# A change to a kernel

A Trainium2 kernel in Tile. Each change is traced through the code before it is run; then its result is given, and at the end why.

## The inputs

From the reference program:

~~~python
D_MODEL = 1024
BATCH = 1
SEQ = 512
DEPTH = 2
DEC_BATCH = 1
DEC_SEQ = 256
PAST_LEN = 128
N_EVEN = (DEPTH + 1) // 2
N_ODD = DEPTH // 2
HY_WIDTH = D_MODEL // 2
HY_SHORT = 3
HY_EMB = 33
HY_BANDS = (HY_EMB - 1) // 2
HY_FILT = 64
HY_INNER = 2
HY_MAX_DECAY = math.log(1e-2) / 0.3
HY_MIN_DECAY = math.log(1e-2) / 1.5
MLA_HEADS = 8
MLA_NOPE = 64
MLA_ROPE = 32
MLA_V = 64
MLA_Q_RANK = 384
MLA_KV_RANK = 256
ROPE_THETA = 10000.0
Q_BLOCK = 128
EVEN_IN = 3 * HY_WIDTH + MLA_Q_RANK + MLA_KV_RANK + MLA_ROPE
EVEN_MIX = HY_WIDTH + MLA_HEADS * MLA_V
CF_WIDTH = D_MODEL // 2
CF_KERNEL = 31
POOL_WIDTH = D_MODEL // 2
POOL_WINDOWS = (2, 4, 8, 16)
POOL_GROUP = POOL_WIDTH // len(POOL_WINDOWS)
ODD_IN = 2 * CF_WIDTH + POOL_WIDTH
ODD_MIX = CF_WIDTH + POOL_WIDTH
D_FF = 4 * D_MODEL
DN_ALPHA = (2 * DEPTH) ** 0.25
DN_BETA = (8 * DEPTH) ** -0.25
LN_EPS = 1e-5
RMS_EPS = 1e-6
kernel_name = 'hyena_mla_conformer_pool_deepnorm_encoder'
_first_inputs = setup_inputs
~~~

The reference program's inputs, by name, type and shape:

~~~text
x_prompt: float32 [1, 512, 1024]
x_sample: float32 [1, 256, 1024]
ev_w_in: float32 [1, 1024, 2208]
hy_conv_w: float32 [1, 3, 1536]
hy_conv_b: float32 [1, 1536]
hy_filt_w1: float32 [1, 33, 64]
hy_filt_b1: float32 [1, 64]
hy_filt_w_inner: float32 [1, 2, 64, 64]
hy_filt_b_inner: float32 [1, 2, 64]
hy_filt_freq: float32 [1, 64]
hy_filt_w_out: float32 [1, 64, 1024]
hy_skip: float32 [1, 512]
mla_q_norm: float32 [1, 384]
mla_w_uq: float32 [1, 384, 768]
mla_kv_norm: float32 [1, 256]
mla_w_ukv: float32 [1, 256, 1024]
ev_w_out: float32 [1, 1024, 1024]
od_w_in: float32 [1, 1024, 1536]
od_b_in: float32 [1, 1536]
cf_dw_w: float32 [1, 31, 512]
cf_dw_b: float32 [1, 512]
cf_ln_g: float32 [1, 512]
cf_ln_b: float32 [1, 512]
pool_w: float32 [1, 4, 128, 128]
pool_scale: float32 [1, 512]
od_w_out: float32 [1, 1024, 1024]
od_b_out: float32 [1, 1024]
ln1_g: float32 [2, 1024]
ln1_b: float32 [2, 1024]
mlp_w1: float32 [2, 1024, 4096]
mlp_w2: float32 [2, 4096, 1024]
ln2_g: float32 [2, 1024]
ln2_b: float32 [2, 1024]
~~~

## The kernel

This version passes the check below. Parts that the changes do not touch are left out, as marked.

~~~python
import math
from contextlib import ExitStack
import numpy as np
import concourse.bass as bass
import concourse.tile as tile
from concourse import mybir
from concourse.masks import make_identity
F32 = mybir.dt.float32
F32R = mybir.dt.float32r
AF = mybir.ActivationFunctionType
ALU = mybir.AluOpType
AX = mybir.AxisListType
P = 128
D = 1024
KD = D // P
LP, LS = 512, 256
T = LP + LS
NT = T // P
SEQS = ((0, LP), (LP, LS))
FF = 4096
ALPHA = float(4.0 ** 0.25)
LN_EPS = 1e-5
RMS_EPS = 1e-6
QSCALE = float(96 ** -0.5)
CK = 31
PADC = CK // 2
WINS = (2, 4, 8, 16)
TWO_PI = 2.0 * math.pi
RC1 = 6.28125
RC2 = float(np.float32(TWO_PI - RC1))
RMAGIC = 12582912.0
LAG = 3
FOI = 1
AHEAD = 4
NZ = 16
RB = 5
SB = 1
SQB = 3
OW = 'pdpdppdp'
PW = "dddd"
FT = 'hhhhhdhdhhhdhhdhhdhhhhhd'
WM = 'pddddd'
WH = 'ddppdpddppdd'
GC = '000000100000'
QW = 'pd'
YL = 'ddddpddpdddd'
PM = 'dpdpdpdpdpdpdpdpdpdpdpppdpdpdpdpdpdp'
ZL = "dddddd"
S1 = "sv fn fa ck cq"
S2 = "x0 tp zc0 zc1"
ORDER = "C0 C1 C2 P3 C3 P2 P1 P0"
NV = ((20, 20, 22, 23), (23, 23, 23, 23))
NA = ((12, 12, 12, 12), (40, 40, 40, 40))
GRP = ((0, 384), (384, 384))
C_CW, C_CB, C_QN, C_KN, C_FI = 0, 36, 48, 51, 53
C_BI, C_DW, C_DB, C_CG, C_CBB, C_PS = 57, 69, 193, 197, 201, 205
NCOL = 209
def _feature_units(w):
    k, m = w.shape
    return w.reshape(k // P, P, m // P, P).transpose(2, 1, 0, 3)
def _moving_units(w):
    k, n = w.shape
    return w.reshape(k // 256, 2, P, n // 512, 512).transpose(3, 0, 2, 1, 4)
def _cols(v):
    v = np.asarray(v)
    return v.reshape(-1, P).T
def _constants():
    f = np.float32
    out = {}
    feats = np.zeros((P, T), f)
    decay = np.zeros((8, P, 512), f)
    dl = np.abs(np.linspace(math.log(1e-2) / 1.5, math.log(1e-2) / 0.3, 512)).astype(f)
    bands = np.linspace(1e-4, 15, 16).astype(f)[None, :]
    n = 0
    for s, (off, L) in enumerate(SEQS):
        t = np.linspace(0.0, 1.0, L).astype(f)[:, None]
        ang = (f(TWO_PI) * np.arange(L, dtype=f)[:, None] / f(L)).astype(f)
        a = (bands * ang).astype(f).astype(np.float64)
        fe = np.concatenate([t, np.cos(a), -np.sin(a)], 1).astype(f)
        feats[:33, off : off + L] = fe.T
        dec = (np.exp((-t * dl).astype(f).astype(np.float64)) / L).astype(f)
        for e in range(2):
            for j in range(L // 256):
                decay[n] = dec[e::2][128 * j : 128 * j + 128]
                n += 1
        decay[6 + s] = dec[0::2][:128]
        decay[6 + s, 0] = 0.0
        h = L // 2
        k = np.arange(h)[None, :]
        nj = h // P
        fw, inv = [], []
        for e in range(2):
            tt = (2 * np.arange(h) + e)[:, None]
            th = np.pi * ((2 * k + 1) * tt % (4 * L)) / (2 * L)
            for fn in (np.cos, np.sin):
                m = fn(th).astype(f)
                fw.append(m.reshape(nj, P, h).transpose(1, 0, 2))
                inv.append(np.ascontiguousarray(m.T).reshape(nj, P, h).transpose(1, 0, 2))
        out[f"mat{s}"] = np.stack(fw + inv[:2], 1).reshape(P, 3, 2 * nj * h)
    out["feats"] = feats
    out["decay"] = decay
    invf = (1.0 / (f(10000.0) ** (np.arange(0, 32, 2, dtype=f) / f(32)))).astype(f)
    tab = np.ones((3, P, T), f)
    for off, L in SEQS:
        a = (np.arange(L, dtype=f)[:, None] * invf[None, :]).astype(f).astype(np.float64)
        c, sn = np.cos(a).T.astype(f), np.sin(a).T.astype(f)
        blk = np.concatenate([c, c, -sn, sn], 0)
        tab[0, 64:, off : off + L] = blk
        tab[1, :64, off : off + L] = blk
        tab[2, :64, off : off + L] = blk
    out["ropetab"] = tab
    sel = np.zeros((P, P), f)
    for p in range(64):
        sel[p, p % 32 :: 32] = 1.0
    out["sel"] = sel
    rc = np.zeros((4, T), f)
    for g, w in enumerate(WINS):
        for off, L in SEQS:
            pos = np.arange(L)
            st, en = np.clip(pos - w // 2, 0, L), np.clip(pos + w // 2, 0, L)
            rc[g, off : off + L] = 1.0 / (en - st).astype(f)
    out["rcount"] = rc
    return out
def _layout(i):
    g = {k: np.asarray(v) for k, v in i.items()}
    out = _constants()
    x = np.concatenate([g["x_prompt"][0], g["x_sample"][0]], 0)
    out["xtok"] = x.reshape(NT, P, D)
    out["xT"] = x.T.reshape(KD, P, T)
    w = g["ev_w_in"][0]
    out["w_hy"] = _feature_units(w[:, :1536])
    kr = w[:, 2176:]
    kr = np.concatenate([kr, kr[:, 16:], kr[:, :16], np.zeros((D, 64), w.dtype)], 1)
    out["w_mla"] = _feature_units(np.concatenate([w[:, 1536:2176], kr], 1))
    wq = g["mla_w_uq"][0].reshape(384, 8, 96)
    nope, x1, x2 = wq[:, :, :64], wq[:, :, 64:80], wq[:, :, 80:]
    heads = []
    for h in range(8):
        rp = [x1[:, h], x2[:, h], x2[:, h], x1[:, h]]
        heads.append(np.concatenate([nope[:, h]] + rp if h % 2 == 0 else rp + [nope[:, h]], 1))
    wq = np.stack(heads, 1).reshape(3, P, 4, 2, P)
    wq = wq.transpose(2, 1, 3, 0, 4).reshape(4, P, 768)
    wkv = g["mla_w_ukv"][0].reshape(2, P, 8, 128)
    wk = wkv[:, :, :, :64].reshape(2, P, 4, P).transpose(2, 1, 0, 3).reshape(4, P, 256)
    out["w_qk"] = np.concatenate([wq, wk], 2)
    out["w_v"] = wkv[:, :, :, 64:].reshape(2, P, 512).transpose(1, 0, 2).reshape(P, 1024)
    out["w_eo"] = _moving_units(g["ev_w_out"][0])
    w = _feature_units(g["od_w_in"][0])
    order = [0, 4, 1, 5, 2, 6, 3, 7, 8, 9, 10, 11]
    out["w_oi"] = w[order]
    out["w_pool"] = g["pool_w"][0].transpose(1, 0, 2).reshape(P, 512)
    out["w_oo"] = _moving_units(g["od_w_out"][0])
    for l in range(2):
        out[f"w1_{l}"] = _feature_units(g["mlp_w1"][l])
        out[f"w2_{l}"] = _moving_units(g["mlp_w2"][l])
    cols = [
        np.concatenate([_cols(g["hy_conv_w"][0][j]) for j in range(3)], 1),
        _cols(g["hy_conv_b"][0]),
        _cols(g["mla_q_norm"][0]),
        _cols(g["mla_kv_norm"][0]),
        np.concatenate([np.stack([g["hy_filt_b1"][0], *g["hy_filt_b_inner"][0], g["hy_filt_freq"][0]])] * 2, 1).T,
        _cols(g["od_b_in"][0])[:, order],
        g["cf_dw_w"][0].T.reshape(4, P, CK).transpose(1, 0, 2).reshape(P, 4 * CK),
        _cols(g["cf_dw_b"][0]),
        _cols(g["cf_ln_g"][0]),
        _cols(g["cf_ln_b"][0]),
        _cols(g["pool_scale"][0]),
    ]
    out["cols"] = np.concatenate(cols, 1)
    rows = []
    for l in range(2):
        rows += [g["ln1_g"][l], g["ln1_b"][l], g["ln2_g"][l], g["ln2_b"][l]]
    out["rows"] = np.stack(rows + [g["od_b_out"][0]])
    out["skip"] = g["hy_skip"]
    fw = np.zeros((P, 3, P), out["cols"].dtype)
    fw[:33, 0, :64] = g["hy_filt_w1"][0]
    fw[:64, 1, :64] = g["hy_filt_w_inner"][0][0]
    fw[:64, 2, :64] = fw[:64, 2, 64:] = g["hy_filt_w_inner"][0][1]
    out["filt_w"] = fw
    out["filt_o"] = np.concatenate([g["hy_filt_w_out"][0]] * 2, 0)
    return {k: np.ascontiguousarray(v) for k, v in out.items()}
class _Encoder:
    def __init__(self, tc, d, outs):
        self.tc, self.nc, self.d, self.outs = tc, tc.nc, d, outs
        self.n = self.nw = 0
        self.nraw = {}
    def pool(self, name, bufs=1, side=None, space=None, reuse="tile"):
        kw = {}
        if side:
            kw["side"] = side
        if space is not None:
            kw["space"] = space
        if space != bass.MemoryType.DRAM:
            kw["reuse_waits"] = reuse
        return self.tc.tile_pool(name=name, bufs=bufs, **kw)
    def t(self, pool, shape, tag, dt=F32, bufs=None):
        self.n += 1
        kw = {} if bufs is None else {"bufs": bufs}
        return pool.tile(shape, dt, tag=tag, name=f"{tag}_{self.n}", **kw)
    def bank(self, use):
        tags = use if self.paired else {"a": "as", "b": "bo"}[use]
        return self.t(self.psum, [P, 512], tags[self.turn(use) % len(tags)], bufs=2)
    def bank2(self, tag):
        return self.t(self.psum, [P, 512], tag, bufs=2)
    def turn(self, use):
        self.turns[use] = self.turns.get(use, 0) + 1
        return self.turns[use]
    def hi(self, dst, src, eng="act"):
        if eng == "act":
            self.nc.scalar.activation(dst, src, AF.Copy)
        elif eng == "pool":
            self.nc.gpsimd.tensor_copy(dst, src)
        else:
            self.nc.vector.tensor_copy(dst, src)
    def lo(self, dst, src, hi, eng="dve"):
        e = self.nc.vector if eng == "dve" else self.nc.gpsimd
        e.tensor_tensor(out=dst, in0=src, in1=hi.bitcast(F32), op=ALU.subtract)
    def split(self, h, l, src, he="act", le="dve"):
        self.hi(h, src, he)
        self.lo(l, src, h, le)
    def ring(self):
        self.nw += 1
        return self.rings[self.nw % len(self.rings)]
    def raw(self, pool):
        return self.t(pool, [P, 1024], "raw", bufs=self.nraw[pool])
    def weights(self, src, n=1024, le="dve"):
        with self.tc.high_priority():
            pool = self.ring()
            raw = self.raw(pool)
            self.nc.sync.dma_start(raw[:, :n], src)
            h = self.t(pool, [P, 1024], "wh", F32R)
            l = self.t(pool, [P, 1024], "wl", F32R)
            self.split(h[:, :n], l[:, :n], raw[:, :n], le=le)
        return h, l
    def mm3(self, out, a, b, start, stop):
        mm = self.nc.tensor.matmul
        mm(out, a[0], b[0], start=start, stop=False)
        mm(out, a[0], b[1], start=False, stop=False)
        mm(out, a[1], b[0], start=False, stop=stop)
    def col(self, c):
        c -= self.col0
        return self.cols[:, c : c + 1]
    def load_cols(self, pool, a, b):
        self.col0 = a
        self.cols = self.t(pool, [P, b - a], "cols")
        self.nc.sync.dma_start(self.cols, self.d["cols"][:, a:b])
    def feature_tile(self, out, wu, x, off, n):
        wh, wl = (w.rearrange("p (k m) -> p k m", k=KD) for w in wu)
        for k in range(KD):
            xs = [q[:, k % 4, off : off + n] for q in x[k // 4]]
            self.mm3(out, (wh[:, k], wl[:, k]), xs, k == 0, k == KD - 1)
    def quads(self, pool, tag="quad"):
        return [
            tuple(self.t(pool, [P, 4, T], tag, F32R) for _ in range(2)) for _ in range(2)
        ]
# ... lines 256 to 284 left out
    def setup(self):
        nc, cp = self.nc, self.cp
        self.ident = self.t(cp, [P, P], "ident")
        make_identity(nc, self.ident)
        self.load_cols(cp, 0, C_BI)
        self.ones = self.t(cp, [P, P], "ones", F32R)
        nc.scalar.activation(self.ones, self.ident, AF.Copy, scale=0.0, bias=1.0)
    def ln_rows(self, pool, r):
        rows = [self.t(pool, [P, D], f"row{j}") for j in range(2)]
        for j, v in enumerate(rows):
            self.nc.sync.dma_start(v, self.d["rows"][r + j : r + j + 1, :].to_broadcast([P, D]))
        return rows
    def newton(self, out, var, tmp, eng):
        nc = self.nc
        eng.tensor_tensor(out=tmp, in0=out, in1=out, op=ALU.mult)
        nc.vector.tensor_tensor(out=tmp, in0=tmp, in1=var, op=ALU.mult)
        nc.vector.tensor_scalar(out=tmp, in0=tmp, scalar1=-0.5, scalar2=1.5, op0=ALU.mult, op1=ALU.add)
        nc.vector.tensor_tensor(out=out, in0=out, in1=tmp, op=ALU.mult)
    def rstd(self, mv, st):
        nc = self.nc
        n = mv.shape[1] // 4
        for i in range(n):
            nc.vector.bn_aggr(mv[:, 2 * i : 2 * i + 2], st[i])
        v = mv[:, : 2 * n].rearrange("p (n c) -> p n c", c=2)[:, :, 1]
        r, t = mv[:, 2 * n : 3 * n], mv[:, 3 * n :]
        nc.vector.tensor_scalar(out=v, in0=v, scalar1=LN_EPS, scalar2=None, op0=ALU.add)
        nc.scalar.activation(r, v, AF.Sqrt)
        nc.vector.reciprocal(r, r)
        if n == 1:
            nc.vector.scalar_tensor_tensor(out=t, in0=r, scalar=v, in1=r, op0=ALU.mult, op1=ALU.mult)
        else:
            nc.vector.tensor_tensor(out=t, in0=r, in1=v, op=ALU.mult)
            nc.vector.tensor_tensor(out=t, in0=t, in1=r, op=ALU.mult)
        nc.vector.tensor_scalar(out=t, in0=t, scalar1=-0.5, scalar2=1.5, op0=ALU.mult, op1=ALU.add)
        nc.vector.tensor_tensor(out=r, in0=r, in1=t, op=ALU.mult)
    def stats(self, t, pool):
        nc = self.nc
        st = self.t(pool, [P, 2, 6], "st", bufs=2)
        mv = self.t(pool, [P, 4], "mv", bufs=4)
        for c in range(2):
            nc.vector.bn_stats(st[:, c], self.acc[t][:, c * 512 : c * 512 + 512])
        self.rstd(mv, [st])
        return mv
    def layer_norm(self, t, rows, pool, xq, bank):
        nc = self.nc
        acc, mv = self.acc[t], self.stats(t, pool)
        (g, b), mean, r, nb = rows, mv[:, 0:1], mv[:, 2:3], mv[:, 3:4]
        halves = [slice(h * 512, h * 512 + 512) for h in range(2)]
        fast = halves if FT[6 * self.site + t] == "d" else halves[1:]
        for sl in fast:
            nc.vector.scalar_tensor_tensor(
                out=acc[:, sl], in0=acc[:, sl], scalar=mean, in1=g[:, sl], op0=ALU.subtract, op1=ALU.mult
            )
        if len(fast) == 1:
            nc.vector.tensor_scalar(out=nb, in0=mean, scalar1=r, scalar2=-1.0, op0=ALU.mult, op1=ALU.mult)
            v = acc[:, halves[0]]
            nc.scalar.activation(v, v, AF.Identity, bias=nb, scale=r)
            nc.gpsimd.tensor_tensor(out=v, in0=v, in1=g[:, halves[0]], op=ALU.mult)
            nc.gpsimd.tensor_tensor(out=v, in0=v, in1=b[:, halves[0]], op=ALU.add)
        for sl in fast:
            nc.vector.scalar_tensor_tensor(
                out=acc[:, sl], in0=acc[:, sl], scalar=r, in1=b[:, sl], op0=ALU.mult, op1=ALU.add
            )
        if xq is None:
            for sl in halves:
                nc.sync.dma_start(self.outs[t][:, sl], acc[:, sl])
        if xq is None:
            return
        for h in (1, 0):
            ps = self.bank(bank)
            for j in range(4):
                k = 4 * h + j
                nc.tensor.transpose(ps[:, j * P : j * P + P], acc[:, k * P : k * P + P], self.ident)
            src = ps.rearrange("p (j t) -> p j t", j=4)
            self.split(xq[h][0][:, :, t * P : t * P + P], xq[h][1][:, :, t * P : t * P + P], src)
    def proj_part(self, ps, mix, t, ws, kps, first, last):
        for i, kp in enumerate(kps):
            for j in range(2):
                k = 2 * kp + j
                a = [q[:, k % 4, t * P : t * P + P] for q in mix[k // 4]]
                b = [w[:, j * 512 : j * 512 + 512] for w in ws[kp]]
                self.mm3(ps, a, b, first and i + j == 0, last and i == len(kps) - 1 and j == 1)
    def proj_add(self, ps, t, c):
        av = self.acc[t][:, c * 512 : c * 512 + 512]
        self.nc.vector.scalar_tensor_tensor(out=av, in0=av, scalar=ALPHA, in1=ps, op0=ALU.mult, op1=ALU.add)
    def proj_weights(self, name, c, kps):
        return {kp: self.weights(self.d[name][c, kp]) for kp in kps}
    def out_proj_even(self, mix, xp, lp):
        self.site = 0
        nc = self.nc
        xq = self.quads(xp)
        for c in range(2):
            ws = self.proj_weights("w_eo", c, range(4))
            for t in range(NT):
                nc.sync.dma_start(self.acc[t][:, c * 512 : c * 512 + 512], self.d["xtok"][t][:, c * 512 : c * 512 + 512])
            if c == 1:
                rows = self.ln_rows(lp, 0)
            for t in range(NT):
                ps = self.bank("b")
                self.proj_part(ps, mix, t, ws, range(4), True, True)
                self.proj_add(ps, t, c)
                if c == 1 and t >= LAG:
                    self.layer_norm(t - LAG, rows, lp, xq, "b")
        for t in range(NT - LAG, NT):
            self.layer_norm(t, rows, lp, xq, "b")
        return xq
    def out_proj_odd(self, odd, xp, lp):
        self.site = 2
        mix, ws, pss, norm = odd
        xq = self.quads(xp)
        rows = self.ln_rows(lp, 4)
        for t, ps in enumerate(pss):
            self.proj_part(ps, mix, t, ws, (0, 1), False, True)
            self.proj_add(ps, t, 0)
        ws = self.proj_weights("w_oo", 1, (2, 3, 0, 1))
        done = []
        def full(t, c):
            ps = self.bank("b")
            self.proj_part(ps, mix, t, ws, (2, 3, 0, 1), True, True)
            self.proj_add(ps, t, c)
        for t in range(4):
            full(t, 1)
            if t >= LAG:
                self.layer_norm(t - LAG, rows, lp, xq, "b")
        norm(1)
        nx = [(4, 1), (5, 1), (4, 0), (5, 0)]
        for i, (t, c) in enumerate(nx):
            if i == 2:
                ws = self.proj_weights("w_oo", 0, (2, 3, 0, 1))
            full(t, c)
            u = 4 - LAG + i
            if u < 4:
                self.layer_norm(u, rows, lp, xq, "b")
        for t in (4, 5):
            self.layer_norm(t, rows, lp, xq, "b")
        return xq
    def mlp(self, l, x, row, xp):
        nc = self.nc
        w1, w2 = self.d[f"w1_{l}"], self.d[f"w2_{l}"]
        self.site = 1 + 2 * l
        H = T // 2
        add, sub = ALU.add, ALU.subtract
        with self.pool("ml") as mp:
            def raw_tile():
                return self.t(mp, [P, 1024], "mraw", bufs=RB)
            def up(ms):
                sq, wus = {}, {}
                for off, n in GRP:
                    for m in ms:
                        if m not in sq:
                            wus[m] = self.weights(w1[m])
                            sq[m] = self.t(mp, [P, T], "sq", bufs=SQB)
                        ps = self.bank2("a")
                        self.feature_tile(ps[:, :n], wus[m], x, off, n)
                        nc.scalar.activation(sq[m][:, off : off + n], ps[:, :n], AF.Relu)
                for m in ms:
                    nc.scalar.activation(sq[m], sq[m], AF.Square)
                return [sq[m] for m in ms]
            def halves(tag, src, n=T):
                v = [self.t(mp, [P, n], tag + q, F32R, bufs=2) for q in "hl"]
                self.split(*v, src)
                return [[q[:, i : i + H] for q in v] for i in range(0, n, H)]
            def tt(o, a, b, op):
                nc.gpsimd.tensor_tensor(out=o, in0=a, in1=b, op=op)
            def operands(a, b):
                o = {}
                s = self.t(mp, [P, T], "s", bufs=SB)
                tt(s[:, :H], a[:, H:], b[:, H:], add)
                tt(s[:, H:], s[:, :H], a[:, :H], sub)
                tt(a[:, H:], a[:, :H], a[:, H:], sub)
                o["A11"], o["S3"] = halves("oa", a)
                o["S1"], o["S2"] = halves("os", s)
                o["A12"], o["A22"] = halves("ob", b)
                tt(b[:, :H], b[:, :H], s[:, H:], sub)
                (o["S4"],) = halves("o4", b[:, :H], H)
                return o
            def moving(e):
                def load(c, h):
                    with self.tc.high_priority():
                        v = raw_tile()
                        nc.sync.dma_start(v, w2[c, 2 * e + h])
                    return v
                def cut(v):
                    with self.tc.high_priority():
                        pool = self.ring()
                        w = [self.t(pool, [P, 1024], q, F32R) for q in ("wh", "wl")]
                        self.split(*w, v)
                    return w
                b11, b12, b22, b21 = load(0, 0), load(1, 0), load(1, 1), load(0, 1)
                yield cut(b11)
                with self.tc.high_priority():
                    tt(b11, b12, b11, sub)
                    t2 = raw_tile()
                    tt(t2, b22, b11, sub)
                yield cut(t2)
                yield cut(b21)
                with self.tc.high_priority():
                    tt(b12, b22, b12, sub)
                yield cut(b12)
                yield cut(b11)
                with self.tc.high_priority():
                    tt(b21, b21, t2, sub)
                yield cut(b21)
                yield cut(b22)
            def accumulate(t, c, v, eng="dve"):
                av = self.acc[t][:, c * 512 : c * 512 + 512]
                (nc.vector if eng == "dve" else nc.gpsimd).tensor_tensor(out=av, in0=av, in1=v, op=ALU.add)
            def products(e, ops):
                w = moving(e)
                u = [self.t(mp, [P, 512], f"u{j}") for j in range(3)]
                def product(name):
                    b, pss = next(w), [self.bank2(g) for g in "sbo"]
                    for j, ps in enumerate(pss):
                        for kt in range(2):
                            self.mm3(
                                ps,
                                [q[:, j * P : j * P + P] for q in ops[kt][name]],
                                [v[:, kt * 512 : kt * 512 + 512] for v in b],
                                kt == 0, kt == 1,
                            )
                    return pss
                def into(r, c, pss, eng="dve"):
                    for j, v in enumerate(pss):
                        accumulate(3 * r + j, c, v, eng)
                def partial(pss):
                    for v, ps in zip(u, pss):
                        nc.vector.tensor_tensor(out=v, in0=v, in1=ps, op=ALU.add)
                if e == 0:
                    for t in range(NT):
                        nc.gpsimd.tensor_scalar(
                            out=self.acc[t], in0=self.acc[t], scalar1=ALPHA, scalar2=None, op0=ALU.mult
                        )
                for v, ps in zip(u, product("A11")):
                    nc.scalar.activation(v, ps, AF.Copy)
                into(0, 0, u, "pool")
                partial(product("S2"))
                into(0, 1, u, "pool")
                yield
                into(0, 0, product("A12"))
                partial(product("S3"))
                into(1, 0, u, "pool")
                into(1, 1, u, "pool")
                yield
                pss = product("S1")
                into(0, 1, pss)
                into(1, 1, pss)
                into(1, 0, product("A22"))
                yield
                into(0, 1, product("S4"))
                yield
            NE = FF // (4 * P)
            tiles = [(4 * e, 4 * e + 2, 4 * e + 1, 4 * e + 3) for e in range(NE)]
            ops = []
            for i in (0, 2):
                ops.append(operands(*up(tiles[0][i : i + 2])))
            for e in range(NE - 1):
                down = products(e, ops)
                ops, hid = [], {}
                for i, m in enumerate(tiles[e + 1]):
                    (sq,) = up((m,))
                    if e == NE - 2:
                        hid[m] = [q for q in zip(*halves("oa" if i < 2 else "ob", sq))]
                    elif i % 2:
                        ops.append(operands(prev, sq))
                    prev = sq
                    next(down)
            if xp:
                xq = self.quads(xp)
            else:
                xq = None
            rows = [raw_tile() for _ in range(2)]
            for j, v in enumerate(rows):
                nc.sync.dma_start(v, self.d["rows"][row + j : row + j + 1, :].to_broadcast([P, D]))
            e = NE - 1
            ws = [[self.weights(w2[c, 2 * e + j]) for j in range(2)] for c in range(2)]
            for t in range(NT):
                for c in range(2):
                    ps = self.bank("b")
                    for k in range(4):
                        a = [q[t // 3][:, t % 3 * P : t % 3 * P + P] for q in hid[4 * e + k]]
                        b = [w[:, (k % 2) * 512 : (k % 2) * 512 + 512] for w in ws[c][k // 2]]
                        self.mm3(ps, a, b, k == 0, k == 3)
                    accumulate(t, c, ps)
                self.layer_norm(t, rows, mp, xq, "a")
            return xq
    def even_mixer(self, mx):
        nc, d = self.nc, self.d
        x = self.quads(mx)
        self.spill = [self.t(self.dr, [P, 6, T], f"spill{q}") for q in "hl"]
        with self.pool("eb") as eb:
            self.h3 = self.t(eb, [P, T], "f3", F32R)
            for kt in range(3):
                for q in range(4):
                    self.t(eb, [P, 512], f"g{kt}{q}")
            with self.pool("s1") as sp:
                wu = self.weights(d["w_mla"][5])
                with self.tc.high_priority():
                    self.load_x(x, eb)
                self.mla_in(x, eb, sp, wu, self.filter_net(eb, sp))
            with self.pool("s2") as sp:
                for tag in S2.split():
                    if tag == "x0":
                        self.x0 = [self.t(sp, [P, T], f"x0{c}") for c in range(4)]
                    elif tag == "tp":
                        self.tmp(sp)
                    else:
                        self.t(sp, [P, 512 if tag == "zc0" else 256], tag, bufs={"zc0": 8, "zc1": 4}[tag])
                gates = self.hyena_in(x, eb, sp, self.filter_freq(eb, sp))
                mix = self.quads(mx)
                self.hyena_freq(eb, sp, mix[0], gates)
        with self.pool("at") as ap:
            self.paired = True
            self.attention(ap, mix[1])
            self.paired = False
        return mix
    def tmp(self, sp):
        return self.t(sp, [P, 512], "tp", bufs=5)
    def buf(self, pool, dt=F32):
        return self.t(pool, [P, 512], "zy", dt, bufs=NZ)
    def load_x(self, x, eb):
        for k in range(KD):
            st = self.buf(eb)
            ld = self.nc.sync.dma_start(st, self.d["xT"][k, :, :LP])
            if k == AHEAD:
                self.ahead = ld
            self.split(x[k // 4][0][:, k % 4, :LP], x[k // 4][1][:, k % 4, :LP], st)
        for k in range(0, KD, 2):
            st = self.buf(eb).rearrange("p (k t) -> p k t", k=2)
            self.nc.sync.dma_start(st, self.d["xT"][k : k + 2, :, LP:].rearrange("k p t -> p k t"))
            h, l = (q[:, k % 4 : k % 4 + 2, LP:] for q in x[k // 4])
            self.split(h, l, st)
    def filter_net(self, gp, sp):
        nc, d = self.nc, self.d
        self.mats = [None, None]
        h = [self.buf(gp)[:, :n] for off, n in SEQS]
        for v, (off, n) in zip(h, SEQS):
            nc.sync.dma_start(v, d["feats"][:, off : off + n])
        fw = self.buf(gp)[:, : 3 * P].rearrange("p (i m) -> p i m", i=3)
        nc.sync.dma_start(fw, d["filt_w"])
        fb = self.t(sp, [P, 3], "fb")
        freq = self.col(C_FI + 3)
        nc.vector.tensor_scalar(out=fb, in0=self.cols[:, C_FI : C_FI + 3], scalar1=freq, scalar2=None, op0=ALU.mult)
        for i in range(3):
            arg = self.t(sp, [P, T], "fa", bufs=2)
            for v, (off, n) in zip(h, SEQS):
                ps = self.bank("b")
                nc.tensor.matmul(ps[:, :n], fw[:, i], v, start=True, stop=True)
                nc.scalar.activation(arg[:, off : off + n], ps[:, :n], AF.Identity, bias=fb[:, i : i + 1], scale=freq)
            n = self.t(sp, [P, T], "fn", bufs=1)
            nc.vector.tensor_scalar(out=n, in0=arg, scalar1=1.0 / TWO_PI, scalar2=RMAGIC, op0=ALU.mult, op1=ALU.add)
            nc.vector.tensor_scalar(out=n, in0=n, scalar1=RMAGIC, scalar2=None, op0=ALU.subtract)
            nc.vector.scalar_tensor_tensor(out=arg, in0=n, scalar=-RC1, in1=arg, op0=ALU.mult, op1=ALU.add)
            nc.vector.scalar_tensor_tensor(out=arg, in0=n, scalar=-RC2, in1=arg, op0=ALU.mult, op1=ALU.add)
            nc.vector.tensor_scalar(out=arg, in0=arg, scalar1=-3.1415925, scalar2=3.1415925, op0=ALU.max, op1=ALU.min)
            if i < 2:
                h = [self.buf(gp)[:, :n] for off, n in SEQS]
            for v, (off, n) in zip(h, SEQS):
                a = arg[:, off : off + n]
                if i < 2:
                    nc.scalar.activation(v, a, AF.Sin)
                    continue
                nc.scalar.activation(a, a, AF.Sin)
                v = self.h3[:, off : off + n].rearrange("p (e t) -> p e t", e=2)
                a = a.rearrange("p (t e) -> p e t", e=2)
                self.hi(v, a)
                self.lo(v[64:], a[64:], v[64:])
            if i == FOI:
                self.dec = {}
                for n, j in enumerate((0, 6, 1, 2, 3)):
                    self.dec[j] = self.decay(gp, j, f"g{n // 4}{n % 4}")
                self.fo = [[self.t(gp, [P, 512], f"g2{2 * c + q}", F32R) for q in range(2)] for c in range(2)]
                for c, v in enumerate(self.fo):
                    raw = self.buf(gp)
                    nc.sync.dma_start(raw, d["filt_o"][:, c * 512 : c * 512 + 512])
                    self.split(*v, raw)
            yield
    def decay(self, pool, j, tag=None):
        if not tag and j in self.dec:
            return self.dec[j]
        v = self.t(pool, [P, 512], tag) if tag else self.tmp(pool)
        self.nc.sync.dma_start(v, self.d["decay"][j])
        return v
    def matrix(self, pool, s, e, src, sp):
        L = SEQS[s][1]
        nj = L // 256
        n = nj * L // 2
        m = [self.t(pool, [P, 2, n], f"m{s}{e}{q}", F32R) for q in "hl"]
        for f in range(2):
            raw = self.tmp(sp)[:, :n]
            self.nc.sync.dma_start(raw, self.d[f"mat{s}"][:, src, f * n : f * n + n])
            self.split(m[0][:, f], m[1][:, f], raw, "act", "pool")
        return [v.rearrange("p f (j k) -> p f j k", j=nj) for v in m]
    def filter_freq(self, gp, sp):
# ... lines 678 to 681 left out
        for s, (off, L) in enumerate(SEQS):
# ... lines 683 to 686 left out
            for e in range(2):
                for j in range(nj):
# ... lines 689 to 695 left out
                    for q in range(2):
# ... lines 697 to 701 left out
                        kk.append(kv)
                    for name, op, dst in (("s", ALU.add, hs), ("d", ALU.subtract, hd)):
                        v = self.tmp(sp)
                        nc.gpsimd.tensor_tensor(out=v, in0=kk[0], in1=kk[1], op=op)
                        if name == "s" and e == 0 and j == 0:
                            nc.vector.scalar_tensor_tensor(
                                out=v[0:1, :], in0=sk, scalar=1.0 / L, in1=v[0:1, :], op0=ALU.mult, op1=ALU.add
                            )
                        hh, hl = (self.buf(gp, F32R) for _ in range(2))
# ... lines 711 to 719 left out
    def freq(self, s, kt, c_in, s_in, out, sp):
# ... lines 721 to 723 left out
        for f, src in ((0, c_in), (1, s_in)):
# ... lines 725 to 734 left out
            lo_, mi_ = out(2 * f), out(2 * f + 1)
            nc.vector.tensor_tensor(out=lo_, in0=pss[0], in1=odd, op=ALU.add)
            if f == 0:
                nc.vector.tensor_tensor(out=mi_, in0=pss[0], in1=odd, op=ALU.subtract)
# ... lines 739 to 742 left out
    def mla_in(self, x, eb, sp, wu, side):
# ... lines 744 to 748 left out
        def save(i, v):
            h = self.t(sp, [P, T], "sv", bufs=2)
            self.split(h.bitcast(F32R), v.bitcast(F32R), v)
            for q in range(2):
                nc.sync.dma_start(self.spill[q][:, i], (h, v)[q])
        def squares(ss, sq, first, last):
            with self.tc.high_priority():
                for ps, (off, n) in zip(ss, SEQS):
                    for q in range(2):
                        nc.tensor.matmul(
                            ps[:, :n], self.ones, sq[q][:, off : off + n],
                            start=first and q == 0, stop=last and q == 1,
                        )
        def finish(cf, c0, i0, cnt, ss):
            rs = self.t(sp, [P, T], "fn")
            var = self.t(sp, [P, T], "fa", bufs=2)
            for ps, (off, n) in zip(ss, SEQS):
                nc.vector.tensor_scalar(
                    out=var[:, off : off + n], in0=ps[:, :n], scalar1=1.0 / (cnt * P), scalar2=RMS_EPS,
                    op0=ALU.mult, op1=ALU.add,
                )
            nc.scalar.activation(rs, var, AF.Ln)
            nc.scalar.activation(rs, rs, AF.Exp, scale=-0.5)
            self.newton(rs, var, self.t(sp, [P, T], "fa", bufs=2), nc.gpsimd)
            for i in range(cnt):
                nc.vector.scalar_tensor_tensor(
# ... lines 775 to 793 left out
        def rope_key():
            ko = [self.t(sp, [P, T], "sqh", F32R, bufs=2), self.t(sp, [P, T], "sql", F32R, bufs=2)]
            for off, n in SEQS:
                ps = self.bank("a")
                nc.tensor.matmul(ps[:, :n], sel, kh[:, off : off + n], start=True, stop=False)
                nc.tensor.matmul(ps[:, :n], sel, kl[:, off : off + n], start=False, stop=True)
                self.split(*(v[:, off : off + n] for v in ko), ps[:, :n])
            for q in range(2):
                nc.sync.dma_start(self.spill[q][:, 5], ko[q].bitcast(F32))
        for c0, i0, cnt, tag in groups:
            cf = [self.t(sp, [P, T], tag, bufs=cnt) for i in range(cnt)]
            ss = [self.bank("b") for _ in SEQS]
            for i in range(cnt):
# ... lines 807 to 822 left out
                sq = self.t(sp, [P, T], "sq")
                nc.gpsimd.tensor_tensor(out=sq, in0=cf[i], in1=cf[i], op=ALU.mult)
                self.lo(sl, sq, sh)
                late.append((ss, (sh, sl), i == 0, i == cnt - 1))
# ... lines 827 to 829 left out
    def hyena_in(self, x, eb, sp, side):
# ... lines 831 to 833 left out
        def unit(m, dst):
            wu = self.weights(d["w_hy"][m], le="pool" if WH[m] == "p" else "dve")
            w = [self.col(C_CW + 12 * j + m) for j in range(3)]
            for s, (off, n) in enumerate(SEQS):
# ... lines 838 to 841 left out
                nc.vector.scalar_tensor_tensor(
                    out=v[:, 1:n], in0=ps[:, : n - 1], scalar=w[0], in1=v[:, 1:n], op0=ALU.mult, op1=ALU.add
                )
                if GC[m] == "1":
                    c3 = self.t(sp, [P, 512], "zc0", bufs=8)[:, : n - 1]
                    nc.scalar.activation(c3, ps[:, 1:n], AF.Copy, scale=w[2])
                    nc.gpsimd.tensor_tensor(out=v[:, : n - 1], in0=v[:, : n - 1], in1=c3, op=ALU.add)
                    continue
                nc.vector.scalar_tensor_tensor(
                    out=v[:, : n - 1], in0=ps[:, 1:n], scalar=w[2], in1=v[:, : n - 1], op0=ALU.mult, op1=ALU.add
                )
        def gates():
            for c in range(4):
                unit(c, [self.x0[c][:, off : off + n] for off, n in SEQS])
                yield
        for c in range(4):
# ... lines 858 to 866 left out
            for s in range(2):
                zc = conv[s][1]
                nc.gpsimd.tensor_tensor(out=zc, in0=zc, in1=conv[s][2], op=ALU.mult)
                z[c].append(zc)
        for _ in side:
# ... lines 872 to 886 left out
    def hyena_freq(self, gp, sp, mix, gates):
        nc, d = self.nc, self.d
        tt = lambda e, o, a, b, op: e.tensor_tensor(out=o, in0=a, in1=b, op=op)
        V, G_ = nc.vector, nc.gpsimd
        Y, first = [{}, {}], []
        for s, (off, L) in enumerate(SEQS):
            for kt in range(L // 256):
# ... lines 894 to 899 left out
                for a, b, g, q in ((zr, sr, gr, br), (zm, sm, gm, bm)):
                    p1 = self.tmp(sp)
                    p2 = self.tmp(sp)
                    E = [V if c == "d" else G_ for c in PM[12 * u + 6 * len(yy) :][:6]]
                    tt(E[0], p1, a, g, ALU.mult)
                    tt(E[1], p2, b, q, ALU.mult)
                    tt(E[2], p1, p1, p2, ALU.subtract)
                    tt(E[3], a, a, q, ALU.mult)
                    tt(E[4], b, b, g, ALU.mult)
                    tt(E[5], a, a, b, ALU.add)
                    yy.append((p1, a, b))
                (ya, wa, t1), (yb, wb, t2) = yy
                outs = []
                for o, a, b, op in (
                    (t1, ya, yb, ALU.add), (t2, wa, wb, ALU.subtract),
                    (gr, ya, yb, ALU.subtract), (gm, wa, wb, ALU.add),
                ):
                    tt(V, o, a, b, op)
                    yh, yl = (self.buf(gp, F32R) for _ in range(2))
                    self.split(yh, yl, o, "act", "pool" if YL[4 * u + len(outs)] == "p" else "dve")
# ... lines 920 to 942 left out
    def attention(self, ap, mix):
        nc, d = self.nc, self.d
        cn = [self.t(ap, [P, 5, T], f"cn{q}", F32R) for q in "hl"]
        K = [[[self.t(ap, [P, T], f"K{r}{i}{q}", F32R) for q in "hl"] for i in range(2)] for r in range(2)]
# ... lines 947 to 951 left out
        for r in range(2):
            tb = self.t(ap, [P, T], f"tab{r}")
            nc.sync.dma_start(tb, d["ropetab"][r])
            tab.append(tb)
            for kk, (a, b) in zip(K[r], ((64, 128), (0, 64))):
                for q in range(2):
                    nc.sync.dma_start(kk[q][a:b].bitcast(F32), self.spill[q][a:b, 5])
        w = {}
        def prep(hd):
            p, o = hd // 2, hd % 2
            if o == 0:
                w[p] = self.weights(d["w_qk"][p], le="pool" if p or QW[0] == "p" else "dve")
                wk = [v[:, 768:].rearrange("p (k m) -> p k m", k=2) for v in w[p]]
                for off, n in SEQS:
                    ps = self.bank("a")
                    for k in range(2):
                        self.mm3(
                            ps[:, :n], [v[:, k] for v in wk], [c[:, 3 + k, off : off + n] for c in cn], k == 0, k == 1
                        )
                    for kk, (a, b) in zip(K[p % 2], ((0, 64), (64, 128))):
                        self.split(kk[0][a:b, off : off + n], kk[1][a:b, off : off + n], ps[a:b, :n])
            wq = [v[:, :768].rearrange("p (h k m) -> p h k m", h=2, k=3) for v in w[p]]
# ... lines 974 to 990 left out
            dg = self.t(ap, [P, NT, P], "dg", F32R, bufs=2)
            nc.gpsimd.tensor_tensor(
                out=dg,
                in0=self.ident.unsqueeze(1).to_broadcast([P, NT, P]),
# ... lines 995 to 1000 left out
        V = [self.t(ap, [P, NT, 4, 192], f"V{q}", F32R) for q in range(2)]
        for t in range(NT):
# ... lines 1003 to 1009 left out
            for v, c in ((dh, 1.0), (dl, 0.0)):
                nc.gpsimd.tensor_scalar(
                    out=v[:, :, 1], in0=self.ident[:, :64].unsqueeze(1).to_broadcast([P, 4, 64]),
                    scalar1=0.0, scalar2=c, op0=ALU.mult, op1=ALU.add,
                )
        for hd in range(8):
# ... lines 1016 to 1035 left out
            if o == 1:
                if p < 3:
                    nc.gpsimd.tensor_tensor(out=op, in0=op, in1=rb, op=ALU.mult)
                for off, L in ((0, T),) if p < 3 else SEQS:
                    o_, r_ = (v[:, off : off + L] for v in (op, rs))
# ... lines 1041 to 1063 left out
    def odd_mixer(self, x, xp, o2):
# ... lines 1065 to 1067 left out
        def norm(s):
            self.conformer_norm(o2, [c[s] for c in co], s, mix[0])
        with self.pool("od", side="right") as op:
# ... lines 1071 to 1092 left out
            def bias(c, ts):
                with self.tc.issue_after(end.ins):
                    for t in ts:
                        v = self.acc[t][:, c * 512 : c * 512 + 512]
                        nc.gpsimd.tensor_tensor(out=v, in0=v, in1=bo[c], op=ALU.add)
            bias(0, range(4))
            for j in range(4):
# ... lines 1100 to 1104 left out
    def conformer_tile(self, op, x, j):
# ... lines 1106 to 1108 left out
        for i, (off, n) in enumerate(SEQS):
            hp = self.t(op, [P, n + 2 * PADC], f"hp{i}", bufs=4)
            nc.gpsimd.memset(hp[:, :PADC], 0.0)
            nc.gpsimd.memset(hp[:, PADC + n :], 0.0)
            pa, pg = (self.bank("a" if j else "b") for _ in range(2))
            self.feature_tile(pa[:, :n], wa, x, off, n)
# ... lines 1115 to 1117 left out
            nc.vector.scalar_tensor_tensor(
                out=hp[:, PADC : PADC + n], in0=pa[:, :n], scalar=self.col(C_BI + 2 * j), in1=sg[:, :n],
                op0=ALU.add, op1=ALU.mult,
            )
            hps.append(hp)
        return hps
    def conv(self, op, co, hp, j, s):
# ... lines 1125 to 1130 left out
        for k in range(nv, CK):
            if k == nv:
                nc.scalar.activation(c2, hp[:, k : k + n], AF.Copy, scale=w(k))
            else:
                c3 = self.t(op, [P, 512], "c3", bufs=2)[:, :n]
                nc.scalar.activation(c3, hp[:, k : k + n], AF.Copy, scale=w(k))
                nc.gpsimd.tensor_tensor(out=c2, in0=c2, in1=c3, op=ALU.add)
        for k in range(1, nv):
            v = co if k < NA[s][j] else c2
            last = nc.vector.scalar_tensor_tensor(
                out=v, in0=hp[:, k : k + n], scalar=w(k), in1=v, op0=ALU.mult, op1=ALU.add
            )
        nc.vector.tensor_tensor(out=co, in0=co, in1=c2, op=ALU.add)
        return last
    def conformer_norm(self, op, co, s, mix):
# ... lines 1146 to 1151 left out
        for t, ps in enumerate(pss):
# ... lines 1153 to 1161 left out
        for t, ps in enumerate(pss):
# ... lines 1163 to 1172 left out
    def pool_in(self, op, x, g):
        nc, d = self.nc, self.d
        PD = 8
        W = T + 3 * PD
        u = self.t(op, [P, W], "up", bufs=2)
        for a, b in ((0, PD), (PD + LP, 2 * PD + LP), (W - PD, W)):
            nc.gpsimd.memset(u[:, a:b], 0.0)
        wu = self.weights(d["w_oi"][8 + g], le="pool" if PW[g] == "p" else "dve")
        for i, (off, n) in enumerate(SEQS):
# ... lines 1182 to 1189 left out
        for lv in range(g + 1):
            a, b = sh[lv]
            nlo, nhi = lo + a, hi - b
            nx = self.t(op, [P, W], "ws", bufs=2)
            nc.gpsimd.tensor_tensor(
                out=nx[:, nlo:nhi], in0=cur[:, nlo - a : nhi - a], in1=cur[:, nlo + b : nhi + b], op=ALU.add
            )
            cur, lo, hi = nx, nlo, nhi
        df = self.t(op, [P, T], "df", bufs=4)
        for i, (off, n) in enumerate(SEQS):
            o = off + PD * (1 + i)
            nc.gpsimd.tensor_tensor(out=df[:, off : off + n], in0=cur[:, o : o + n], in1=rc[:, off : off + n], op=ALU.mult)
            end = nc.gpsimd.tensor_tensor(out=df[:, off : off + n], in0=df[:, off : off + n], in1=u[:, o : o + n], op=ALU.subtract)
        return df, end
    def pool_out(self, op, df, g, mix):
# ... lines 1205 to 1217 left out
def kernel(**inputs):
# ... lines 1219 to 1222 left out
    d = {
        k: nc.dram_tensor(f"in_{k}", a.shape, mybir.dt.from_np(a.dtype), kind="ExternalInput").ap()
# ... lines 1225 to 1227 left out
    for name, n in (("y_prompt", LP), ("y_sample", LS)):
        o = nc.dram_tensor(name, (n, D), F32, kind="ExternalOutput").ap()
# ... lines 1230 to 1235 left out
~~~

## The check

Each version is built for the chip and then run in the instruction-level simulator with its race detector on. The run must end, and the outputs must be finite and agree with the reference within bounds. A version can fail by a data race, a semaphore race, a deadlock, NaN or inf, wrong values, a read of memory that it has not written, or a refusal by the build. The simulator fills memory that was never written with NaN and refuses most reads of bytes that still belong to an earlier tile. Tile gives a tile its slot at its first write; tiles of one tag take their slots in the order in which the code first writes them, while other ready work may be reordered; a deadlock over slots is found when the kernel is built.

## Change 1, to the kernel above

~~~diff
--- before.py
+++ after.py
@@ -33,9 +33,9 @@
 FOI = 1
 AHEAD = 4
 NZ = 16
-RB = 5
+RB = 4
 SB = 1
-SQB = 3
+SQB = 4
 OW = 'pdpdppdp'
 PW = "dddd"
 FT = 'hhhhhdhdhhhdhhdhhdhhhhhd'
~~~

### Trace

1. Hunk, in diff order.
   - `RB = 5` becomes `RB = 4`: the slot count of tag `mraw` in pool `ml`, taken by `raw_tile()` as [P, 1024] F32, 4096 bytes per partition each.
   - `SQB = 3` becomes `SQB = 4`: the slot count of tag `sq` in the same pool, [P, T] F32, 768 × 4 = 3072 bytes each.
   - No index, PSUM tag, shape or engine changes.

2. Space. The pool changes by −4096 + 3072 = −1024 bytes per partition, so it shrinks. Nothing is lost there.

3. `sq`, now four slots. Is any tile read after its slot returns? `up(tiles[0][i : i + 2])` makes two `sq` tiles, and `operands(a, b)` reads and overwrites both. The next call makes two more. In the main loop `(sq,) = up((m,))` makes one per trip, and `prev` holds at most one older tile until `operands(prev, sq)`. At most two must live together, so three sufficed and four only lets Relu run further ahead. In the last round `hid[m]` holds the split `oa`/`ob` tiles, not `sq`. This hunk closes.

4. `mraw`, who holds slots. For e = 0, `moving(0)` runs `b11, b12, b22, b21 = load(0, 0), load(1, 0), load(1, 1), load(0, 1)`. Each `load` calls `raw_tile()` and its DMA is the first write. Four tiles take four slots, and the pool is now full. The next `raw_tile()` is `t2`, first written by `tt(t2, b22, b11, sub)`. Can one of the four be released before that write?

5. Later accessors of each tile.
   - `b11`: read by the `t2` write itself, and later by the second `yield cut(b11)`. It cannot free first.
   - `b22`: read by the `t2` write, then by `tt(b12, b22, b12, sub)` and the final `cut(b22)`. It cannot free first.
   - `b21`: after `cut(b21)` comes `tt(b21, b21, t2, sub)`, which reads `t2`. It cannot free first.
   - `b12`: read by `tt(b11, b12, b11, sub)`, rewritten by `tt(b12, b22, b12, sub)`, last read by `cut(b12)`. None of these names `t2`, so data alone would let it finish.

6. Can `cut(b12)` be reordered ahead of `t2`? It writes `wh` and `wl` tiles out of `self.ring()`. The cuts run in the order b11, t2, b21, b12, each advancing `self.nw` by one, unless a `weights` call falls between. Tiles of one tag are first written in code order. `cut(t2)` writes its `wh` only after `t2` exists.

7. Interleaving, by hand. `products` is a generator: the first `next(down)` runs A11 (`cut(b11)`) and S2 (`cut(t2)`), then yields. Before the second `next(down)`, `up((m,))` makes one `weights` call, taking one ring turn. Then A12 takes `cut(b21)` and S3 takes `cut(b12)`. Ring turns: b11 n, t2 n+1, weights n+2, b21 n+3, b12 n+4. This corrects the plain sequence of step 6: `cut(b12)` is three turns after `cut(t2)`, not two.

8. Does that share a ring? With one ring or three, `cut(b12)` is behind `cut(t2)` on the same tag, and the cycle is direct. With two rings, `cut(b12)` shares with `cut(b11)` and with the `weights` tile at n+2, so the direct tag order does not bind it. The length of `self.rings` is in left-out lines.

9. Other edges for two rings. The `wh` of b12 needs a slot in its ring behind those of n and n+2. The n+2 weights feed `feature_tile` into bank `a`, which needs no `t2`. So whether `cut(b12)` can get ahead turns on the unseen number and depth of rings and on how far the scheduler reaches past the blocked `t2`. In code order, however, the `t2` write stands ahead of the only work that could free a slot, under `high_priority()`. `tt` puts it on gpsimd, the same queue as `tt(b12, b22, b12, sub)`. The rescue therefore needs that later instruction and its cut to be scheduled past a blocked earlier one.

10. Rest of `mraw`. The two `rows` tiles at the end come after every `moving` tile, and four slots would hold them. Later rounds e = 1 to 6 repeat the five-tile pattern, and so does the second `mlp`.

11. Forecast. `moving` holds five raw tiles at once in code order, and `RB = 4` gives four slots. `t2` waits for a slot whose holders are read by, or come after, its own write; only an out-of-order finish of `b12` could break this. The most probable first failure is a slot deadlock found at build. Races or wrong data are less likely, since slot reuse waits for release.

Verdict before the run: it deadlocks (chance of passing: 8 in 100).

### Result

The version deadlocked.

~~~text
DeadlockException: Deadlock detected!
Tile raw_974_5019 (needed by I-5020, InstDMACopy from kernel.py::230) is waiting for a slot of tag 'raw' of pool 'rb' (bufs=1); all of that tag's slots are held by raw_938_4790.
Tile mraw_907_4613 (needed by I-4614, InstTensorTensor from kernel.py::448) is waiting for a slot of tag 'mraw' of pool 'ml' (bufs=4); all of that tag's slots are held by mraw_898_4573, mraw_899_4575, mraw_900_4577, mraw_901_4579.
Tile raw_1108_5808 (needed by I-5809, InstDMACopy from kernel.py::230) is waiting for a slot of tag 'raw' of pool 'ra' (bufs=2); all of that tag's slots are held by raw_954_4910, raw_998_5155.
Tile obh_924_4718 (needed by I-4720, InstActivation from kernel.py::210) is waiting for a slot of tag 'obh' of pool 'ml' (bufs=2); all of that tag's slots are held by obh_864_4354, obh_885_4495.
Tile osh_922_4714 (needed by I-4716, InstActivation from kernel.py::210) is waiting for a slot of tag 'osh' of pool 'ml' (bufs=2); all of that tag's slots are held by osh_862_4350, osh_883_4491.
Tile oah_920_4710 (needed by I-4712, InstActivation from kernel.py::210) is waiting for a slot of tag 'oah' of pool 'ml' (bufs=2); all of that tag's slots are held by oah_860_4346, oah_881_4487.
If the tiles on a line above must be live at the same time, raise bufs= for their tag or give some of them another tag.
  line 1231, in kernel: with tile.TileContext(nc, schedule_with_timeline_sim=True) as tc:
~~~

## Trying a fix

Steps 4, 5 and 11 found it: mraw_907_4613 is t2, written by I-4614; mraw_898_4573, mraw_899_4575, mraw_900_4577 and mraw_901_4579 are the four loads filling bufs=4. The repair must cap live raw tiles at four while keeping both new counts.

~~~diff
--- before.py
+++ after.py
@@ -471,5 +471,5 @@
                         self.split(*w, v)
                     return w
-                b11, b12, b22, b21 = load(0, 0), load(1, 0), load(1, 1), load(0, 1)
+                b11, b12, b22 = load(0, 0), load(1, 0), load(1, 1)
                 yield cut(b11)
                 with self.tc.high_priority():
@@ -478,4 +478,5 @@
                     tt(t2, b22, b11, sub)
                 yield cut(t2)
+                b21 = load(0, 1)
                 yield cut(b21)
                 with self.tc.high_priority():
@@ -484,5 +485,6 @@
                 yield cut(b11)
                 with self.tc.high_priority():
-                    tt(b21, b21, t2, sub)
+                    tt(b21, b21, b22, sub)
+                    tt(b21, b21, b11, add)
                 yield cut(b21)
                 yield cut(b22)
~~~

Three loads plus t2 fill four slots. The last reader of t2 is now its cut, so b21 can take that slot. As t2 = b22 - b11, subtracting b22 and adding the updated b11 gives the same operand up to fp32 rounding, and both tiles are still live. The pool stays 1024 bytes smaller than before the change. Remaining risks are a hidden slot cycle in the rings and the small rounding difference; neither looks likely. Chance of passing: 90 in 100.

The patched version passed the check.

The run confirms that four slots suffice once `b21` is loaded after `cut(t2)` and `t2` is not read after that cut; it is no evidence from a chip, where the version was not run. The patch cures the fault and keeps both new counts. It gives up the early load of `b21` and adds one gpsimd operation per round. Both `mlp` calls share `moving`, so no other place needs mending. `SQB = 4` was not tested alone.

## Why change 1 failed

The rule comes from the build's message: a tile waits while all of its tag's slots are held. Before the change `RB = 5` gave `t2` a slot of its own beside the four loads. The message does not name the edge that kept `b12` from finishing first; likely it is the slots of its cut, or its place behind earlier cuts. No `sq` tile waits, so `SQB = 4` could stay.

On a chip. The build stops while the instructions are being ordered, so no program exists and nothing reaches a chip.

The trace in hindsight. Steps 4 and 5 decided it. Step 8 builds on a plain rotation over one, two or three rings, as in "With two rings, `cut(b12)` shares with `cut(b11)`", and that model is false here. Counting ids, raw_938 is turn n+5 and raw_974 is n+10, both in `rb`; raw_954 is n+8 and raw_998 is n+13, both in `ra`. No plain rotation over two, three or four entries gives that, so the case split over ring counts does not apply.

Step 7's one `weights` call between the yields is confirmed by oah_920 and raw_938. Step 9's doubt, that `b12` might free first, is settled: it did not. That doubt rested on left-out lines and a guess about reordering. Step 3 holds: no `sq` tile waits, and the patched version passes with `SQB = 4`. It also passes with `RB = 4`, so the count was too small only for the old order of loads and uses.

To carry over. When a `bufs` count is lowered, count the tiles of that tag that are first written, in code order, before one of them has had its last use, and check whether each holder's last use depends on, or is queued after, the tile that would wait.
